# A change to a kernel

A Trainium2 kernel in raw Bass. Each change is traced through the code before it is run; then its result is given, and at the end why.

## The inputs

From the reference program:

~~~python
D_MODEL = 1024
BATCH = 1
SEQ = 1024
DEPTH = 1
CHUNK = 64
D_MIX = D_MODEL
W_GROUP = D_MIX // 4
GMLP_GROUPS = 4
GMLP_DG = W_GROUP // GMLP_GROUPS
GMLP_CHUNK = 128
DSA_HEADS = 4
DSA_HEAD_DIM = W_GROUP // DSA_HEADS
IDX_HEADS = 8
IDX_DIM = 32
DSA_TOPK = 256
DSA_QBLK = 128
POOL_GROUPS = 4
POOL_DG = W_GROUP // POOL_GROUPS
POOL_WINDOWS = (2, 4, 8, 16)
SWA_HEADS = 4
SWA_KV_HEADS = 2
SWA_HEAD_DIM = W_GROUP // SWA_HEADS
SWA_WINDOW = 128
REL_BUCKETS = 32
REL_MAX_DIST = 1024
D_FF = 2816
CONV_WIDTH = 3
EPS = 1e-6
NEG_INF = -1e30
IN_WIDTHS = (2 * W_GROUP,
             W_GROUP, W_GROUP, W_GROUP,
             IDX_HEADS * IDX_DIM, IDX_DIM, IDX_HEADS,
             W_GROUP,
             W_GROUP,
             SWA_KV_HEADS * SWA_HEAD_DIM,
             SWA_KV_HEADS * SWA_HEAD_DIM)
N_IN = (2 * W_GROUP + 3 * W_GROUP + IDX_HEADS * IDX_DIM + IDX_DIM + IDX_HEADS
        + W_GROUP + W_GROUP + 2 * SWA_KV_HEADS * SWA_HEAD_DIM)
def setup_inputs(seed: int = 0) -> dict:
    key = jax.random.key(seed)
    ks = jax.random.split(key, 20)
    def nrm(k, shape, s):
        return jax.random.normal(k, shape, jnp.float32) * s
    return {
        "x": nrm(ks[0], (BATCH, SEQ, D_MODEL), 1.0),
        "c": nrm(ks[1], (BATCH, D_MODEL), 1.0),
        "w_ada": nrm(ks[2], (DEPTH, D_MODEL, 6 * D_MODEL), 0.5 * D_MODEL ** -0.5),
        "b_ada": nrm(ks[3], (DEPTH, 6 * D_MODEL), 0.01),
        "norm1_g": 1.0 + nrm(ks[4], (DEPTH, D_MODEL), 0.02),
        "norm2_g": 1.0 + nrm(ks[5], (DEPTH, D_MODEL), 0.02),
        "w_in": nrm(ks[6], (DEPTH, D_MODEL, N_IN), D_MODEL ** -0.5),
        "gmlp_ws": nrm(ks[7], (DEPTH, GMLP_GROUPS, GMLP_CHUNK, GMLP_CHUNK), GMLP_CHUNK ** -0.5),
        "gmlp_bs": 1.0 + nrm(ks[8], (DEPTH, GMLP_GROUPS, GMLP_CHUNK), 0.02),
        "pool_w": nrm(ks[9], (DEPTH, POOL_GROUPS, POOL_DG, POOL_DG), POOL_DG ** -0.5),
        "pool_scale": 0.5 + nrm(ks[10], (DEPTH, W_GROUP), 0.1),
        "swa_sinks": nrm(ks[11], (DEPTH, SWA_HEADS), 0.5),
        "rel_bias": nrm(ks[12], (REL_BUCKETS, DSA_HEADS + SWA_HEADS), 0.5),
        "mix_out_g": 1.0 + nrm(ks[13], (DEPTH, D_MIX), 0.02),
        "w_out": nrm(ks[14], (DEPTH, D_MIX, D_MODEL), D_MIX ** -0.5),
        "ffn_w_up": nrm(ks[15], (DEPTH, D_MODEL, 2 * D_FF), D_MODEL ** -0.5),
        "ffn_conv_w": nrm(ks[16], (DEPTH, CONV_WIDTH, D_FF), CONV_WIDTH ** -0.5),
        "ffn_conv_b": nrm(ks[17], (DEPTH, D_FF), 0.01),
        "ffn_w_down": nrm(ks[18], (DEPTH, D_FF, D_MODEL), D_FF ** -0.5),
        "final_g": 1.0 + nrm(ks[19], (D_MODEL,), 0.02),
    }
def setup_inputs(seed=0):
    import zlib
    import numpy as np
    out = dict(_drawn_inputs(seed))
    spreads = {}
    factors = {'b_ada': 3.544,
     'norm1_g': 5.956,
     'norm2_g': 8.0,
     'gmlp_bs': 8.0,
     'swa_sinks': 8.0,
     'mix_out_g': 8.0,
     'ffn_conv_b': 8.0,
     'final_g': 2.83}
    for name, (base, spread) in spreads.items():
        noise = np.random.default_rng([zlib.crc32(name.encode()), seed]).standard_normal(out[name].shape)
        drawn = base * np.exp(spread * noise) if base else spread * noise
        out[name] = __import__('jax').numpy.asarray(drawn.astype(out[name].dtype))
    for name, factor in factors.items():
        out[name] = (out[name] * factor).astype(out[name].dtype)
    return out
~~~

## The kernel

This version passes the check below. Parts that the changes do not touch are left out, as marked.

~~~python
from contextlib import ExitStack
import numpy as np
import concourse.bass as bass
from concourse import mybir
F32 = mybir.dt.float32
F32R = mybir.dt.float32r
F16 = mybir.dt.float16
I32 = mybir.dt.int32
U8 = mybir.dt.uint8
ALU = mybir.AluOpType
ACT = mybir.ActivationFunctionType
AX = mybir.AxisListType.X
P = 128
D = 1024
S = 1024
KD = D // P
NBLK = S // P
HALF = 512
HB = HALF // P
# ... lines 20 to 26 left out
HEADS, HD = 4, 64
# ... lines 28 to 47 left out
    at, n = {}, 0
    for b in TOP_BLOCKS:
        at[b] = n
# ... lines 51 to 55 left out
def build(nc, a, out):
    with ExitStack() as ctx:
        def at(name, shape, offset):
            return nc.alloc_sbuf_tensor_at(name, shape, F32, offset=BASE + offset)
        def sem(name):
            return ctx.enter_context(nc.semaphore(name))
        RA, RB, RC, RD, RE, RG, RH = 0, 65536, 98304, 131072, 155648, 163840, 180736
# ... lines 63 to 68 left out
        gm = at("gm", [P, NBLK, 2 * W], RA + 24704)
        gm_sq = at("gm_sq", [P, 2, W], RA + 41088)
        y_hi = at("y_hi", [P, KD, HALF], RA)
        y_lo = at("y_lo", [P, KD, HALF], RA + 16384)
        act_hi = at("act_hi", [P, 8, HALF], RA)
        act_lo = at("act_lo", [P, 8, HALF], RA + 16384)
        x2_of = [at("x2_0", [P, KD, HALF], RA + 32768), at("x2_1", [P, KD, HALF], RD)]
        p_late = at("p_late", [P, 2, 4, P], RA + 28672)
        swa_bias = at("swa_bias", [P, HEADS, 2 * P], RA + 43136)
        swa_bias_in = at("swa_bias_in", [P, HEADS, 2 * P], RC + 24704)
        bias_0 = at("bias_0", [P, HEADS, HALF], RA + 49152)
        logit4 = at("logit4", [P, 4, HALF], RA + 57344)
        conv_in = at("conv_in", [P, 2, 2 + HALF], RA + 49152)
        conv_t = at("conv_t", [P, 2, HALF], RA + 53760)
        act_f = at("act_f", [P, 2, HALF], RA + 57856)
        fin_o = at("fin_o", [P, KD, HALF], RA + 49152)
# ... lines 85 to 94 left out
        h2_lo = at("h2_lo", [P, KD, HALF], RB + 16384)
        sum_x = at("sum_x", [P, S], RB + 8192)
        rms_x = at("rms_x", [P, S], RB + 12288)
# ... lines 98 to 103 stand in the diff
        kiwi_lo = at("kiwi_lo", [64, S], RC + 4096)
        stage = [at("stage_0", [P, S], RC + 24704), at("stage_1", [P, S], RC + 4096),
                 at("stage_2", [P, S], RC + 8192)]
        zc = [at("zc_0", [P, 16 + S], RC + 16384), at("zc_1", [P, 16 + S], RC + 20544)]
        y = at("y", [P, NBLK, D], RC)
# ... lines 109 to 114 left out
        w_ada0 = at("w_ada0", [P, 2, 2, D], RD)
        w_first = [at(f"w_first_{i}", [P, 2, KD, P], o) for i, o in enumerate((RD + 16384, RD + 24576, RG))]
# ... lines 117 to 119 left out
        w_ada1 = at("w_ada1", [P, 2, D], RE)
# ... lines 121 to 128 left out
        fbias = at("fbias", [HEADS * 2, S + P], RG + 4608)
# ... lines 130 to 132 left out
        unread_of = [nc.alloc_sbuf_tensor_at(f"unread_{i}", [P, 2, S], U8, offset=BASE + o)
                     for i, o in enumerate((RC + 28800, RG))]
        junk_late = nc.alloc_sbuf_tensor_at("junk_late", [P, 4, W], U8, offset=BASE + RG + 2048)
        w_raw = at("w_raw", [P, 2, KD, P], RH)
# ... lines 137 to 139 left out
        def small(name, shape):
            t = at(name, shape, small_at[0])
            small_at[0] += -(-4 * int(np.prod(shape[1:])) // 32) * 32
            assert BASE + small_at[0] <= 229344, small_at[0]
            return t
        ident = small("ident", [P, P])
        ws_t = small("ws_t", [P, 4, P])
# ... lines 147 to 152 stand in the diff
        ones = small("ones", [P, P])
        conv_w = small("conv_w", [P, NF, 4])
        gm_b = small("gm_b", [P, 4])
# ... lines 156 to 160 left out
        mod = small("mod", [P, 48])
        scale_g = small("scale_g", [P, 2, KD])
# ... lines 163 to 170 left out
        b_scale = small("b_scale", [P, KD])
# ... lines 172 to 186 left out
        ps = ctx.enter_context(nc.psum_tensor("ps", [P, 8, 512], F32))
        h2_t = (ps[:, 2], ps[:, 3])
        found, bound, keep = (ps[:, 7, 384 + 4 * i:388 + 4 * i] for i in range(3))
# ... lines 190 to 195 stand in the diff
        qk_dram = nc.dram_tensor("qk_dram", (2, 2 * HEADS, HD, S), F32, kind="Internal")
        def backwards(ap):
            *dims, (step, n) = ap.ap
# ... lines 199 to 202 left out
        x_loaded = [sem(f"x_loaded_{i}") for i in range(4)]
        ada_w_first = [sem(f"ada_w_first_{i}") for i in range(KD)]
        ada_w_rest = [sem(f"ada_w_rest_{i}") for i in range(2)]
# ... lines 206 to 211 stand in the diff
        mod_ready = sem("mod_ready")
        bias_row_made = sem("bias_row_made")
        bias_row_out = sem("bias_row_out")
# ... lines 215 to 218 left out
        squares_added = sem("squares_added")
# ... lines 220 to 222 left out
        rms_spread = sem("rms_spread")
        rms_kept = sem("rms_kept")
        y_turned = sem("y_turned")
        norm_scaled = sem("norm_scaled")
# ... lines 227 to 232 stand in the diff
        unit_out = sem("unit_out")
        wi_turned = sem("wi_turned")
# ... lines 235 to 317 left out
        dve_chain = sem("dve_chain")
# ... lines 319 to 327 left out
        def group_bases(h):
            n, f, res = half_base(h) + N_OUT, 0, []
            for g, nf in enumerate(GROUPS):
                res.append((g, nf, n, n + 2 * nf, f))
                n += 2 * nf + KD
                f += nf
# ... lines 334 to 339 stand in the diff
        IDLE_BANK = 5
        BY_POOL = 2
# ... lines 342 to 355 left out
        def w_of(n):
            at_ = {0: 0, 1: 1, N_FIRST: 2}.get(n)
# ... lines 358 to 363 stand in the diff
            return 2 * (b // HB) + b % 2
        def sq_bank(h, g):
# ... lines 366 to 372 left out
                                  qk_dram.ap()[part, 0:HEADS].rearrange("h d s -> d h s")[:, :, P * b:P * b + P]
                                  ).then_inc(q_loaded[b % 2], 16)
# ... lines 375 to 385 stand in the diff
                if i == 0:
                    sp.dma_start(rel[:], a["rel_bias"]).then_inc(rel_loaded, 16)
                    sp.dma_start(onehot[:], a["onehot"]).then_inc(rel_loaded, 16)
            for name, dst in (("b_ada", b_ada), ("norm_g", norm_g), ("ident", ident)):
# ... lines 390 to 411 stand in the diff
            for name, dst in (("mix_g", mix_g), ("fin_g", fin_g), ("conv_w", conv_w), ("gm_b", gm_b),
                              ("ws_t", ws_t), ("pool_c", pool_c)):
                sp.dma_start(dst[:], a[name]).then_inc(params_loaded, 16)
            sp.dma_start(sinks[:], a["sinks"].partition_broadcast(P)).then_inc(params_loaded, 16)
            sp.dma_start(pool_s[:], a["pool_s"].partition_broadcast(P)).then_inc(params_loaded, 16)
            for i in range(4, KD):
                load_ada(i)
# ... lines 419 to 421 left out
            for n in range(ADA_UNIT, N_IN):
                if n == N_FIRST:
                    sp.wait_ge(qi_stored, 64)
                if n >= N_FIRST:
# ... lines 426 to 442 left out
            def loads(first, count, h):
                with sp.Fori(0, count // 2, 1) as i:
                    for j in range(2):
                        sp.wait_ge(w_lo_ready, first + j - 1 + 2 * i)
                        sp.dma_start(w_raw[:, (first + j) % 2], w[first - N_HALF * h + j + 2 * i]
                                     ).then_inc(w_loaded[(first + j) % 2], 16)
# ... lines 449 to 479 left out
            for n in range(N_SEQ, N_SEQ + 2):
                sp.wait_ge(w_lo_ready, n - 1)
                sp.dma_start(w_raw[:, n % 2], w[0]).then_inc(w_loaded[n % 2], 16)
# ... lines 483 to 486 left out
        def _(pool):
            def w_lo_unit(slot, ready, i=None):
                pool.wait_ge(w_hi_ready, ready)
                pool.tensor_tensor(r(w_lo[:, slot]), w_raw[:, slot], w_hi[:, slot],
                                   ALU.subtract).then_inc(w_lo_ready, 1)
            def lo(n):
                hi_t, lo_t = w_of(n)
                raw = w_raw[:, n % 2]
                pool.wait_ge(w_hi_ready, n + 1)
                if n == U_KIWI:
                    raw, hi_t, lo_t = raw[:, :, 64:], hi_t[:, :, 64:], hi_t[:, :, 64:]
                pool.tensor_tensor(r(lo_t), raw, hi_t, ALU.subtract).then_inc(w_lo_ready, 1)
# ... lines 499 to 512 left out
            pool.wait_ge(w_lo_ready, N_FIRST)
# ... lines 514 to 516 left out
            def ada_products(n):
                for c in (16 + 2 * (n - ADA_UNIT), 17 + 2 * (n - ADA_UNIT)):
                    pool.wait_ge(ada_w_rest[c % 2], 16 * (n - ADA_UNIT + 1))
                    t = w_ada1[:, c % 2]
                    pool.tensor_tensor(t, t, cond[:], ALU.mult).then_inc(ada_weighted, 1)
# ... lines 522 to 528 left out
            for n in range(N_FIRST, N_IN):
# ... lines 530 to 538 left out
                if n >= U_POOL:
                    pool.wait_ge(w_lo_ready, n + 2)
                if n == U_POOL:
# ... lines 542 to 546 left out
                    pool.sem_inc(pool_summed, 1)
# ... lines 548 to 554 left out
                elif n == U_POOL + 4:
                    doubled(win_b, 4, win_a, 0)
                    doubled(win_a, 8, win_b, 64)
                    pool.sem_inc(pool_summed, 1)
# ... lines 559 to 562 left out
            pool.sem_inc(pool_ready, 1)
# ... lines 564 to 566 left out
            def masked_bias(I):
# ... lines 568 to 570 left out
                pool.tensor_tensor(bias_e[:, I % 2, 0:P * (b + 1)], backwards(bias_0[:, hd, 0:P * (b + 1)]),
                                   score[:, SC[b]:SC[b] + P * (b + 1)], ALU.add).then_inc(bias_and_mask, 1)
            def late_masked_bias(I):
# ... lines 574 to 578 left out
                pool.tensor_tensor(t, t, backwards(score[:, SC[b]:SC[b] + P * (b + 1)]), ALU.add).then_inc(bias_and_mask, 1)
# ... lines 580 to 587 left out
            for h in range(2):
# ... lines 589 to 601 left out
                for j in range(2):
                    n = nb + N_OUT + j
                    pool.wait_ge(w_hi_ready, n + 1)
                    pool.tensor_tensor(r(up_lo[j][:]), w_raw[:, n % 2], up_hi[:, j], ALU.subtract).then_inc(w_lo_ready, 1)
# ... lines 606 to 638 left out
            pool.wait_ge(rms_kept, 2)
# ... lines 640 to 643 left out
        def _(act):
            def split_hi(slot, ready_sem, ready, used):
# ... lines 646 to 648 left out
                act.activation(r(w_hi[:, slot]), w_raw[:, slot], ACT.Copy).then_inc(w_hi_ready, 1)
            def hi(n):
                rs, rv = raw_ready(n)
# ... lines 652 to 663 stand in the diff
                    act.wait_ge(squares_added, n - 1)
                act.activation(sq_x(n) if n else sum_x[:], x_sb[:, n], ACT.Square, scale=D ** -0.5).then_inc(squares_ready, 1)
# ... lines 666 to 678 stand in the diff
                    act.activation(r(hi_t(g)), h2_t[g % 2], ACT.Identity, bias=bias(g)).then_inc(norm_hi, 1)
                    after(g)
# ... lines 681 to 690 stand in the diff
            def relus(quad):
                for i in range(4 * quad, 4 * quad + 4):
                    n = DOTS[i][2]
# ... lines 694 to 699 left out
            def pool_scale(row, sums, win):
                rows = slice(row, row + 64)
                act.activation(sums[rows, 32:], sums[rows, 32:], ACT.Copy, scale=1.0 / win).then_inc(pool_scaled, 1)
            def v_evac(g):
# ... lines 704 to 706 left out
                act.activation(dst, ps[:, 4 + g % 3].rearrange("p (b c) -> p b c", b=HB), ACT.Copy).then_inc(v_out, 1)
            def stack_queries(b):
                for j, part in enumerate((0, 1, 0)):
# ... lines 710 to 712 left out
            def evac(n):
                act.wait_ge(unit_done, n + 1)
                src = ps[:, bank_of(n):bank_of(n) + 2].rearrange("p b c -> p (b c)")
                f = ACT.Copy
# ... lines 717 to 737 left out
                if U_Q <= n < U_V:
# ... lines 739 to 741 left out
                    act.activation(r(qk_hi[:]), qk_f[:], ACT.Copy).then_inc(qk_hi_ready, 1)
            def ada_sums(n):
                for c in (16 + 2 * (n - ADA_UNIT), 17 + 2 * (n - ADA_UNIT)):
                    act.wait_ge(ada_weighted, c - 15)
                    t = w_ada1[:, c % 2]
                    act.activation(t, t, ACT.Copy, accum_out=ada[:, c:c + 1]).then_inc(ada_rest_summed, 1)
# ... lines 748 to 761 left out
            for j in range(2):
                act.activation(r(ki_st[IDX_DIM * j:IDX_DIM * j + IDX_DIM]), kiwi[0:IDX_DIM], ACT.Copy).then_inc(ki_hi_ready, 1)
# ... lines 764 to 797 left out
            def gate_inputs(b):
                act.wait_ge(gm_turned, b + 1)
                act.activation(gm[:, b], ps[:, 4 + b % 2], ACT.Copy).then_inc(gm_out, 1)
# ... lines 801 to 807 left out
            def swa_probs_back(b, j):
# ... lines 809 to 812 left out
                if b == 0:
                    act.activation(swa_pt[:, j, 1::2], src[:, 1::2], ACT.Copy).then_inc(swa_probs, 1)
                else:
                    act.activation(swa_pt[:, j], src, ACT.Copy).then_inc(swa_probs, 1)
# ... lines 817 to 829 left out
            for h in range(2):
# ... lines 831 to 840 left out
                def probs_back(i, e):
# ... lines 842 to 845 left out
                    act.activation(p_t[:, e, 0:b + 1], ps[:, 1].rearrange("p (h c) -> p h c", h=4)[:, 0:b + 1],
                                   ACT.Copy).then_inc(dsa_probs, 1)
# ... lines 848 to 935 left out
                for i, g in enumerate(Y_ORDER):
                    act.wait_ge(y_turned, KD * h + i + 1)
                    act.activation(r(y_hi[:, g]), ps[:, Y_BANKS[h][i]], ACT.Copy, scale=mix_g[:, g:g + 1]).then_inc(norm_hi, 1)
                def square(g, j, J, q, bank):
                    act.wait_ge(squares_added, q - 1)
                    act.wait_ge(residual_added, J + 3)
                    act.activation(ps[:, bank + j], x2_of[h][:, g], ACT.Square, scale=D ** -0.5).then_inc(squares_ready, 1)
# ... lines 943 to 953 left out
                def split_first_up(j):
                    n = nb + N_OUT + j
                    act.wait_ge(*raw_ready(n))
                    act.activation(r(up_hi[:, j]), w_raw[:, n % 2], ACT.Copy).then_inc(w_hi_ready, 1)
# ... lines 958 to 982 left out
                def conv_input(f, row, u, done=None):
# ... lines 984 to 986 left out
                    act.activation(conv_in[:, u, 0:2], halo[:, row], ACT.Copy).then_inc(halo_in, 1)
                    act.wait_ge(halo_in, f + 1)
                    act.activation(conv_in[:, u, 2:], ps[:, u], ACT.Copy)
                    act.activation(halo[:, row], ps[:, u, HALF - 2:], ACT.Copy).then_inc(halo_out, 1)
# ... lines 991 to 997 left out
                def act_split(f, tile, u):
                    act.wait_ge(act_ready, f + 1)
                    act.activation(r(act_hi[:, tile]), act_f[:, u], ACT.Copy).then_inc(act_hi_ready, 1)
# ... lines 1001 to 1051 left out
            root(4, FIN_BANKS[1])
            for g in range(BY_POOL):
                act.activation(fin_o[:, g], x2_of[1][:, g], ACT.Copy, scale=fin_g[:, g:g + 1]).then_inc(final_scaled, 1)
            act.wait_ge(rms_spread, 6)
            act.activation(sum2[:], ps[:, 6], ACT.Copy).then_inc(rms_kept, 1)
# ... lines 1057 to 1060 left out
        def _(dve):
            def vlink(ins):
                link(dve, dve_chain, ins)
            def add_squares(n0, count, ring, acc):
                for n in range(n0, n0 + count):
                    dve.wait_ge(squares_ready, n + 1)
                    dve.tensor_tensor(acc, acc, ring[:, n % 2], ALU.add).then_inc(squares_added, 1)
                    dve.wait_ge(squares_added, n + 1)
            def root(m, blocks=HB):
                dve.wait_ge(root_ready, m + 1)
                dve.reciprocal(root_r[:, 0:blocks], root_s[:, 0:blocks]).then_inc(root_inverted, 1)
            def ada_tile(i, j):
                dve.wait_ge(ada_w_first[i], 32)
# ... lines 1074 to 1090 stand in the diff
                dve.scalar_tensor_tensor(out=r(h_lo[:, i]), in0=h_t[:, i % 2], scalar=mod[:, i:i + 1], in1=h_hi[:, i],
# ... lines 1092 to 1098 stand in the diff
                dve.tensor_tensor(r(lo_t), raw, hi_t, ALU.subtract).then_inc(w_lo_ready, 1)
            for n in range(1, KD):
                dve.wait_ge(squares_ready, n + 1)
                dve.tensor_tensor(sum_x[:], sum_x[:], sq_x(n), ALU.add).then_inc(squares_added, 2 if n == 1 else 1)
# ... lines 1103 to 1123 stand in the diff
                    ada_tile(i + 1, 0)
                rest(i)
                if i + 1 < KD:
                    ada_tile(i + 1, 1)
            dve.wait_ge(params_loaded, 16 * 8)
            def split_tiles(t0, n0, count, make, lo_t, shift):
# ... lines 1130 to 1132 left out
                for g in range(count):
# ... lines 1134 to 1139 left out
                    dve.scalar_tensor_tensor(out=r(lo_), in0=h2_t[g % 2], scalar=shift(g), in1=hi_,
                                             op0=ALU.add, op1=ALU.subtract).then_inc(norm_lo, 1)
# ... lines 1142 to 1146 left out
            dve.tensor_tensor(kiwi[:], ps[0:64, bank_of(U_KIWI):bank_of(U_KIWI) + 2].rearrange("p b c -> p (b c)"),
                              kiwi_lo[:], ALU.add).then_inc(kiwi_summed, 1)
# ... lines 1149 to 1156 left out
            def accumulate(quad):
                for i in range(4 * quad, 4 * quad + 4):
# ... lines 1159 to 1164 left out
                    else:
                        dve.wait_ge(scores_added, i)
                        dve.scalar_tensor_tensor(out=dst, in0=ps[:, 4 + i % 4, 0:n], scalar=wgt, in1=dst,
                                                 op0=ALU.mult, op1=ALU.add).then_inc(scores_added, 1)
# ... lines 1169 to 1181 left out
            def search():
                for which, blocks in enumerate(SEARCHES):
# ... lines 1184 to 1240 left out
                    dve.sem_inc(masks_ready, 1)
# ... lines 1242 to 1322 left out
            def pool_outputs(half):
                dve.wait_ge(pool_done, half + 1)
                for j in range(2):
                    b = 4 * half + 2 * j
                    ins = dve.tensor_tensor(y[:, b:b + 2, 2 * W:3 * W], ps[:, j].rearrange("p (b c) -> p b c", b=2),
# ... lines 1328 to 1346 left out
            for h in range(2):
# ... lines 1348 to 1434 left out
                if h == 0:
                    for k in range(NBLK + BEHIND + 1):
# ... lines 1437 to 1461 left out
                        if k == 3:
# ... lines 1463 to 1465 left out
                            dve.tensor_tensor(scale_g[:, 1], scale_g[:, 1], norm_g[:, 1], ALU.mult).then_inc(mod_ready, 1)
# ... lines 1467 to 1485 left out
                def column(n, o, bank, gate, q, sq=0):
                    dve.wait_ge(unit_done, n + 1)
                    dve.scalar_tensor_tensor(out=o, in0=ps[:, bank], scalar=gate, in1=o,
                                             op0=ALU.mult, op1=ALU.add).then_inc(residual_added, 1)
                    if q is not None:
                        dve.wait_ge(squares_ready, q[0] + 1)
                        dve.wait_ge(squares_added, q[0])
                        dve.tensor_tensor(sum2[:], sum2[:], ps[:, sq + q[1]], ALU.add).then_inc(squares_added, 1)
# ... lines 1494 to 1515 left out
                else:
                    root(2)
                    vlink(dve.memset(sum2[:], 0.0))
                    for g in range(KD):
                        column(nb + g, x2[:, g], 2 + g % 2, mod[:, 2 * KD + g:2 * KD + g + 1], (s0 - KD + g, g % 2))
                        if g == 0:
                            dve.wait_ge(rms_spread, 3)
                        final_norm(0, g)
                root(1 + 2 * h)
                dve.wait_ge(rms_spread, 2 + 2 * h)
# ... lines 1526 to 1531 left out
                def up(f, w_row, u, done, between=None):
                    dve.wait_ge(conv_in_ready, f + 1)
                    dve.scalar_tensor_tensor(out=ps[:, u], in0=conv_in[:, u, 1:HALF + 1],
                                             scalar=conv_w[:, w_row, 1:2], in1=ps[:, u],
                                             op0=ALU.mult, op1=ALU.add).then_inc(conv_tap_added, 1)
                    dve.wait_ge(conv_tap_added, f + 1)
                    dve.scalar_tensor_tensor(out=ps[:, u], in0=conv_in[:, u, 0:HALF],
                                             scalar=conv_w[:, w_row, 0:1], in1=ps[:, u],
                                             op0=ALU.mult, op1=ALU.add).then_inc(conv_done, 1)
# ... lines 1541 to 1582 left out
            dve.wait_ge(rms_spread, 5)
# ... lines 1584 to 1586 left out
        def _(pe):
            for signal in (halo_in, halo_out, conv_in_ready, conv_done, gelu_ready, act_ready, act_hi_ready, act_lo_ready, conv_tap_added):
                pe.sem_inc(signal, 2)
            pe.sem_inc(residual_added, 2)
            def turn_over(count, bank=IDLE_BANK):
                for _ in range(count):
# ... lines 1593 to 1600 left out
            def row_sums(count, bank, sums, blocks=HB):
                pe.wait_ge(squares_added, count)
                for t in range(blocks):
                    mm = pe.matmul(ps[:, bank, t:t + 1], sums[:, P * t:P * t + P], ones[:, 0:1], start=True, stop=True)
                mm.then_inc(mean_square, 1)
            def spread(m, bank, blocks=HB):
# ... lines 1607 to 1610 left out
                tr.then_inc(rms_spread, 1)
            def warm(count):
                for _ in range(count):
                    pe.matmul(ps[:, 4, 0:P], ones[:], ones[:], start=True, stop=True)
            pe.wait_ge(consts_set, 3)
            warm(16)
            pe.wait_ge(rel_loaded, 32)
# ... lines 1618 to 1635 stand in the diff
                            mm = pe.matmul(ps[:, bank], r(hi_t[:, kk]), r(xl(kk)), start=False,
                                           stop=(n == U_KIWI and kk == KD - 1))
                        for bank, xh, xl in in_parts(n):
                            if n != U_KIWI:
                                mm = pe.matmul(ps[:, bank], r(lo_t[:, kk]), r(xh(kk)), start=False, stop=(kk == KD - 1))
                        if kk == KD - 1:
                            mm.then_inc(unit_done, 1)
            def gemm(slot, nk, parts, ready, *waits, tiles=None, beside=None, first=None, order=None):
                hi_t, lo_t = first or (w_hi[:, slot], w_lo[:, slot])
                pe.wait_ge(w_lo_ready, ready)
                for signal, val in waits:
                    pe.wait_ge(signal, val)
                for i, kk in enumerate(order or range(nk)):
# ... lines 1649 to 1654 left out
                    for bank, xh, xl in parts:
                        mm = pe.matmul(ps[:, bank], r(lo_t[:, kk]), r(xh(kk)), start=False, stop=last_k)
                    if beside and not last_k:
                        beside(kk)
                mm.then_inc(unit_done, 1)
# ... lines 1660 to 1683 left out
            for n in range(N_FIRST, N_IN):
                if n == DOT_UNIT:
                    pe.wait_ge(unit_out, N_FIRST)
                    pe.wait_ge(kiwi_summed, 1)
                    for b in TOP_BLOCKS:
                        mm = pe.matmul(ps[:, 6, 8 * (b - 2):8 * (b - 2) + 8], kiwi[:, P * b:P * b + P],
                                       ident[0:64, WI_COL:WI_COL + IDX_HEADS], start=True, stop=True)
                    mm.then_inc(wi_turned, 1)
# ... lines 1692 to 1712 left out
            def swa_logits(b):
# ... lines 1714 to 1716 left out
                for h in (0, 2, 1, 3):
                    rows = slice(64 * (h // 2), 64 * (h // 2) + 64)
                    mm = pe.matmul(ps[:, 2 + h // 2, 2 * P * (h % 2) + c0:2 * P * (h % 2) + 2 * P],
                                   dq[rows, h % 2, P * b:P * b + P], dk[rows, P * (b - 1) + c0:P * (b + 1)],
                                   start=True, stop=True)
                mm.then_inc(swa_logits_ready, 1)
# ... lines 1723 to 1730 left out
            def swa_values(b):
# ... lines 1732 to 1735 left out
                for h in range(HEADS):
                    for c in cs:
                        mm = pe.matmul(ps[:, 7, HD * h:HD * h + HD],
                                       swa_pt[:, h // 2, 2 * (h % 2) + c], dv[:, b - 1 + c, HD * (h // 2):HD * (h // 2) + HD],
                                       start=(c == cs[0]), stop=(c == 1))
                mm.then_inc(swa_product, 1)
            def pooled(half):
# ... lines 1743 to 1747 left out
                for b in range(4 * half, 4 * half + 4):
                    for t in range(2):
                        at_ = W * (b % 2) + P * t
                        mm = pe.matmul(ps[:, (b // 2) % 2, at_:at_ + P], zc[t][:, 16 + P * b:16 + P * b + P],
                                       pool_w[:, t], start=True, stop=True)
                mm.then_inc(pool_done, 1)
# ... lines 1754 to 1773 left out
            for h in range(2):
                def logits(i):
# ... lines 1776 to 1782 left out
                    for e in range(2):
                        for part in range(2):
                            mm = pe.matmul(ps[:, 4 + e, 0:n], r(q_st[q_place(b)][:, part, 2 * t + e]),
                                           r(k_st[:, 2 * t + e, 0:n]), start=(part == 0), stop=(part == 1))
                        mm.then_inc(dsa_logits_ready, 1)
# ... lines 1788 to 1797 left out
                def values(i, e):
# ... lines 1799 to 1803 left out
                    for t in range(b + 1):
                        mm = pe.matmul(ps[:, 0, HD * hd:HD * hd + HD], p_t[:, e, t],
# ... lines 1806 to 1884 left out
                def late_logits(I):
# ... lines 1886 to 1891 left out
                    for c in range(0, n, 512):
                        w_ = min(512, n - c)
                        for part in range(2):
                            mm = pe.matmul(ps[:, 2 + c // 512, 0:w_], r(q_st[q_place(b)][:, part, hd]),
                                           r(k_st[:, hd, c:c + w_]), start=(part == 0), stop=(part == 1))
                    mm.then_inc(dsa_logits_ready, 1)
# ... lines 1898 to 1905 left out
                def late_values(I, c):
# ... lines 1907 to 1910 left out
                    for t in range(4 * c, min(4 * c + 4, b + 1)):
                        mm = pe.matmul(ps[:, 7, HD * hd:HD * hd + HD], p_late[:, c, t - 4 * c], v[:, t, HD * hd:HD * hd + HD],
                                       start=(t == 0), stop=(t == b))
                    mm.then_inc(late_valued, 1)
                def first_up(nu, F):
                    pe.wait_ge(w_lo_ready, nu + 2)
# ... lines 1917 to 1919 left out
                    for kk in range(KD):
                        pe.wait_ge(norm_lo, n0 + KD + kk + 1)
                        for j, bank in enumerate((0, 4)):
                            pe.matmul(ps[:, bank], r(up_hi[:, j, kk]), r(h2_hi[:, kk]), start=(kk == 0), stop=False)
                            pe.matmul(ps[:, bank], r(up_hi[:, j, kk]), r(h2_lo[:, kk]), start=False, stop=False)
                            mm = pe.matmul(ps[:, bank], r(up_lo[j][:, kk]), r(h2_hi[:, kk]), start=False, stop=(kk == KD - 1))
                            if kk == KD - 1:
                                mm.then_inc(unit_done, 1)
# ... lines 1928 to 1985 left out
    return np.repeat(c, 64, axis=0).astype(np.float32)
# ... lines 1987 to 1992 left out
def weight_units(w_in, w_out, w_up, w_down):
# ... lines 1994 to 1998 left out
    def unit(m):
        return m.reshape(-1, P, P).transpose(1, 0, 2)
# ... lines 2001 to 2003 left out
    index_keys = np.pad(w_in[:, 1536:1576], ((0, 0), (0, 24)))
    units = (tiles(1280, 2) + [np.concatenate([index_keys, index_keys], axis=1)] + tiles(512, 2) + tiles(768, 2) + tiles(1024, 2)
# ... lines 2006 to 2011 left out
    for nf in GROUPS:
# ... lines 2013 to 2015 left out
        if nf < KD:
            rows = np.concatenate([rows, np.zeros((P * (KD - nf), D), np.float32)], axis=0)
        units += [unit(rows[:, P * j:P * j + P]) for j in range(KD)]
        f0 += nf
    return np.ascontiguousarray(np.stack(units))
def kernel(x, c, w_ada, b_ada, norm1_g, norm2_g, w_in, gmlp_ws, gmlp_bs, pool_w, pool_scale,
# ... lines 2022 to 2025 left out
    def by_feature(vec):
        return np.asarray(vec).reshape(-1, P).T
    arrays = {
# ... lines 2029 to 2034 stand in the diff
        "conv_w": np.stack([by_feature(t) for t in (*np.asarray(ffn_conv_w)[0], np.asarray(ffn_conv_b)[0])], axis=2),
        "gm_b": np.asarray(gmlp_bs)[0].T,
        "ident": np.eye(P, dtype=np.float32),
        "ws_t": np.asarray(gmlp_ws)[0].transpose(2, 0, 1),
        "pool_w": pool_blocks(np.asarray(pool_w)[0]),
        "pool_c": pool_counts(),
        "sinks": np.asarray(swa_sinks)[0],
        "pool_s": np.asarray(pool_scale)[0],
        "rel_bias": np.asarray(rel_bias),
        "onehot": bias_onehot(),
        "fin_g": by_feature(np.asarray(final_g)),
        "w": weight_units(np.asarray(w_in)[0], np.asarray(w_out)[0], np.asarray(ffn_w_up)[0],
                          np.asarray(ffn_w_down)[0]),
    }
    arrays = {n: np.ascontiguousarray(v) for n, v in arrays.items()}
    nc = bacc.Bacc("TRN2", target_bir_lowering=False, num_devices=1)
    ins = {n: nc.dram_tensor(f"in_{n}", v.shape, F32, kind="ExternalInput").ap() for n, v in arrays.items()}
    out = nc.dram_tensor("out", (D, S), F32, kind="ExternalOutput").ap()
    build(nc, ins, out)
    res = run_bass_kernel_spmd(nc, [{f"in_{n}": v for n, v in arrays.items()}], core_ids=[0])
    return np.ascontiguousarray(res.results[0]["out"].T).reshape(1, S, D)
~~~

## The check

Each version is built for the chip and then run in the instruction-level simulator with its race detector on. The run must end, and the outputs must be finite and agree with the reference within bounds. A version can fail by a data race, a semaphore race, a deadlock, NaN or inf, wrong values, a read of memory that it has not written, or a refusal by the build. The simulator fills memory that was never written with NaN and refuses most reads of bytes that still belong to an earlier tile. The race detector takes semaphore waits and drains, with what follows from them, as order. Queue order serves between TensorE's matmuls and transposes, except in the row-tile case below; on another engine it does not order a compute instruction's write after an earlier compute instruction's read, whatever the distance. It also counts as data races, when nothing orders them, two engines on one PSUM bank and 32-partition quadrant, reads included; two matmuls from different row tiles of one tiling mode into one bank and quadrant; and two Pool instructions in which different Q7 cores both read or both write the same 16 partitions, the cores being counted from each operand's start partition. A wait on an engine's compute instruction covers its earlier compute instructions. Most reads of SBUF or PSUM bytes last written under another tensor's name are refused, padding included.

## Change 1, to the kernel above

~~~diff
--- before.py
+++ after.py
@@ -98,6 +98,8 @@
         h_t = at("h_t", [P, 2, S], RB)
         junk = at("junk", [P, 4, W], RB)
         cond = at("cond", [P, D], RB + 28672)
+        w_raw_late = [at(f"w_raw_late_{i}", [P, KD, P], RA + o) for i, o in enumerate((28672, 61440))]
+        w_ada_t = [[at(f"w_ada_t_{i}_{j}", [P, KD, P], RA + 16384 + 4096 * i + 32768 * j) for j in range(2)] for i in range(2)]
         x_sb = at("x_sb", [P, KD, S], RC)
         za_t = at("za_t", [P, 4, S], RC)
         kiwi = at("kiwi", [64, S], RC)
@@ -147,6 +149,7 @@
         pool_s = small("pool_s", [P, W])
         pool_c = small("pool_c", [P, 2, 16])
         b_ada = small("b_ada", [P, 48])
+        c_col = small("c_col", [P, KD])
         norm_g = small("norm_g", [P, 2, KD])
         mix_g = small("mix_g", [P, KD])
         fin_g = small("fin_g", [P, KD])
@@ -190,6 +193,7 @@
         found_bound = ps[:, 7, 384:392]
         def r(ap):
             return ap.bitcast(F32R)
+        c_dram = nc.dram_tensor("c_dram", (P, KD), F32, kind="Internal")
         f_dram = nc.dram_tensor("f_dram", (8, S + P), F32, kind="Internal")
         bias_rows = bass.AP(tensor=f_dram, offset=0, ap=[[1, P], [S + P, HEADS], [1, HALF]])
         qi_dram = nc.dram_tensor("qi_dram", (2, IDX_HEADS, IDX_DIM, S), F32, kind="Internal")
@@ -206,6 +210,12 @@
         consts_set = sem("consts_set")
         c_loaded = sem("c_loaded")
         cond_ready = sem("cond_ready")
+        cond_stored = sem("cond_stored")
+        cond_loaded = sem("cond_loaded")
+        ada_t_loaded = [sem(f"ada_t_loaded_{i}") for i in range(2)]
+        ada_dotted = sem("ada_dotted")
+        ada_read = sem("ada_read")
+        shift_ready = sem("shift_ready")
         ada_summed = sem("ada_summed")
         ada_weighted = sem("ada_weighted")
         ada_rest_summed = sem("ada_rest_summed")
@@ -227,6 +237,7 @@
         norm_hi = sem("norm_hi")
         norm_lo = sem("norm_lo")
         w_loaded = [sem(f"w_loaded_{i}") for i in range(2)]
+        w_late_loaded = [sem(f"w_late_loaded_{i}") for i in range(2)]
         w_hi_ready = sem("w_hi_ready")
         w_lo_ready = sem("w_lo_ready")
         unit_done = sem("unit_done")
@@ -334,6 +345,8 @@
             return res
         N_SEQ = N_IN + 2 * N_HALF
         N_FIRST = 4
+        ADA_BY_PE = 2
+        ADA_BANKS = ((6, 5), (7, 7))
         DOT_UNIT = 5
         DOT_STEPS = len(DOTS) // IDX_HEADS
         FIN_BANKS = (4, 0)
@@ -358,6 +371,8 @@
             if at_ is None:
                 return w_hi[:, n % 2], w_lo[:, n % 2]
             return w_first[at_][:, 0], w_first[at_][:, 1]
+        def raw_of(n):
+            return w_raw_late[n - 2] if n in (2, 3) else w_raw[:, n % 2]
         def bank_of(n):
             return 2 * (n if n < N_FIRST else n % 2)
         def q_place(b):
@@ -375,11 +390,13 @@
         def sq_x(n):
             return ps[:, 2 * (n % 2):2 * (n % 2) + 2].rearrange("p b c -> p (b c)")
         def raw_ready(n):
-            return w_loaded[n % 2], 16 * (n // 2 + 1)
+            if n in (2, 3):
+                return w_late_loaded[n - 2], 16
+            return w_loaded[n % 2], 16 * (n // 2 + (n < 2))
         block = ctx.enter_context(nc.Block())
         @block.sync
         def _(sp):
-            sp.dma_start(cond[:], a["c"].partition_broadcast(P)).then_inc(c_loaded, 16)
+            sp.dma_start(c_col[:], a["c"].rearrange("(p k) -> p k", k=KD)).then_inc(c_loaded, 16)
             xs = a["x"].rearrange("(k p) s -> p k s", p=P)
             for i in range(4):
                 sp.dma_start(x_sb[:, 2 * i:2 * i + 2], xs[:, 2 * i:2 * i + 2]).then_inc(x_loaded[i], 16)
@@ -390,22 +407,29 @@
                 sp.dma_start(dst[:], a[name]).then_inc(first_params_loaded, 16)
             w = a["w"].rearrange("u p k c -> u p (k c)")
             def load(n):
-                if n >= 2:
+                if n >= N_FIRST:
                     sp.wait_ge(w_lo_ready, n - 1)
-                sp.dma_start(w_raw[:, n % 2], w[n]).then_inc(w_loaded[n % 2], 16)
+                sp.dma_start(raw_of(n)[:] if n in (2, 3) else raw_of(n), w[n]).then_inc(raw_ready(n)[0], 16)
             wa = a["w_ada"].rearrange("(c p) d -> p c d", p=P)
             def load_ada(i):
-                if i >= 2:
-                    sp.wait_ge(ada_summed, 2 * (i - 1))
+                if i >= ADA_BY_PE + 2:
+                    sp.wait_ge(ada_summed, 2 * (i - ADA_BY_PE - 1))
                 for j in range(2):
                     sp.dma_start(w_ada0[:, i % 2, j], wa[:, KD * j + i]).then_inc(ada_w_first[i], 16)
+            def load_ada_t(i):
+                for j in (1, 0):
+                    sp.dma_start(w_ada_t[i][j][:], a["w_ada_t"][i, j]).then_inc(ada_t_loaded[i], 16)
+            sp.wait_ge(cond_ready, 1)
+            sp.dma_start(c_dram.ap(), c_col[:]).then_inc(cond_stored, 16)
+            load_ada_t(0)
             load(0)
             load(1)
-            load_ada(0)
-            load_ada(1)
-            load_ada(2)
+            load_ada_t(1)
             load(2)
             load(3)
+            sp.wait_ge(cond_stored, 16)
+            sp.dma_start(cond[:], c_dram.ap().rearrange("p k -> (p k)").partition_broadcast(P)).then_inc(cond_loaded, 16)
+            load_ada(2)
             load_ada(3)
             sp.wait_ge(bias_row_out, 1)
             sp.dma_start(f_dram.ap(), fbias[:]).then_inc(bias_row_stored, 16)
@@ -652,12 +676,12 @@
                 act.wait_ge(rs, rv)
                 if n > N_FIRST:
                     act.wait_ge(unit_done, n - 1)
-                act.activation(r(w_of(n)[0]), w_raw[:, n % 2], ACT.Copy).then_inc(w_hi_ready, 1)
+                act.activation(r(w_of(n)[0]), raw_of(n)[:] if n in (2, 3) else raw_of(n), ACT.Copy).then_inc(w_hi_ready, 1)
             def hi_in(n, i, step=2):
                 rs, rv = raw_ready(n)
                 split_hi(n % 2, rs, rv + 8 * step * i, n - 1 + step * i)
             act.wait_ge(c_loaded, 16)
-            act.activation(cond[:], cond[:], ACT.Silu).then_inc(cond_ready, 1)
+            act.activation(c_col[:], c_col[:], ACT.Silu).then_inc(cond_ready, 1)
             for n in range(KD):
                 act.wait_ge(x_loaded[n // 2], 16)
                 if n >= 3:
@@ -666,13 +690,11 @@
             def root(m, bank, blocks=HB):
                 act.wait_ge(mean_square, m + 1)
                 act.activation(root_s[:, 0:blocks], ps[:, bank, 0:blocks], ACT.Sqrt, bias=eps[:]).then_inc(root_ready, 1)
+            act.wait_ge(bias_row_made, 1)
+            act.activation(fbias[:].rearrange("p (a b) -> p a b", a=3), ps[0:8, 5:8, 0:384], ACT.Copy).then_inc(bias_row_out, 1)
+            root(0, 2, NBLK)
             hi(0)
             hi(1)
-            root(0, 2, NBLK)
-            act.wait_ge(rms_spread, 1)
-            act.activation(rms_x[:], ps[:, 0:2].rearrange("p b c -> p (b c)"), ACT.Copy).then_inc(rms_kept, 1)
-            act.wait_ge(bias_row_made, 1)
-            act.activation(fbias[:].rearrange("p (a b) -> p a b", a=3), ps[0:8, 5:8, 0:384], ACT.Copy).then_inc(bias_row_out, 1)
             def split_tiles(t0, n0, count, hi_t, bias, after):
                 for g in range(count):
                     act.wait_ge(norm_scaled, t0 + g + 1)
@@ -681,10 +703,14 @@
             def h_tile(g):
                 act.wait_ge(norm_scaled, g + 1)
                 act.activation(r(h_hi[:, g]), h_t[:, g % 2], ACT.Identity, bias=mod[:, g:g + 1]).then_inc(norm_hi, 1)
+            act.wait_ge(shift_ready, 1)
             h_tile(0)
+            act.activation(rms_x[:], ps[:, 0:2].rearrange("p b c -> p (b c)"), ACT.Copy).then_inc(rms_kept, 1)
             hi(2)
             hi(3)
             for g in range(1, KD):
+                if g == KD - 1:
+                    act.wait_ge(w_lo_ready, N_FIRST)
                 h_tile(g)
             act.wait_ge(bias_row_stored, 16)
             hi(N_FIRST)
@@ -1074,17 +1100,25 @@
                 t, c = w_ada0[:, i % 2, j], KD * j + i
                 dve.scalar_tensor_tensor(out=t, in0=t, scalar=1.0, in1=cond[:], op0=ALU.mult, op1=ALU.mult,
                                          accum_out=ada[:, c:c + 1]).then_inc(ada_summed, 1)
+            def scale_from_pe(i):
+                dve.wait_ge(ada_dotted, 3 * i + 1)
+                vlink(dve.scalar_tensor_tensor(out=scale_g[:, 0, i:i + 1], in0=ps[:, ADA_BANKS[i][1], 1:2],
+                                               scalar=b_scale[:, i:i + 1], in1=norm_g[:, 0, i:i + 1],
+                                               op0=ALU.add, op1=ALU.mult))
+            def shift_from_pe(i):
+                dve.wait_ge(ada_dotted, 2 * i + 2)
+                dve.tensor_tensor(mod[:, i:i + 1], ps[:, ADA_BANKS[i][0], 0:1], b_ada[:, i:i + 1], ALU.add).then_inc(shift_ready, 1)
             def shift_scale(i):
-                dve.wait_ge(ada_summed, 2 * i + 2)
+                dve.wait_ge(ada_summed, 2 * (i - ADA_BY_PE) + 2)
                 dve.tensor_tensor(mod[:, i:i + 1], ada[:, i:i + 1], b_ada[:, i:i + 1], ALU.add)
                 vlink(dve.scalar_tensor_tensor(out=scale_g[:, 0, i:i + 1], in0=ada[:, KD + i:KD + i + 1],
                                                scalar=b_scale[:, i:i + 1], in1=norm_g[:, 0, i:i + 1],
                                                op0=ALU.add, op1=ALU.mult))
-            def scaled(i):
+            def scaled(i, rms=rms_x[:]):
                 if i >= 2:
                     dve.wait_ge(norm_lo, i - 1)
                     dve.wait_ge(norm_hi, i - 1)
-                dve.scalar_tensor_tensor(out=h_t[:, i % 2], in0=x_sb[:, i], scalar=scale_g[:, 0, i:i + 1], in1=rms_x[:],
+                dve.scalar_tensor_tensor(out=h_t[:, i % 2], in0=x_sb[:, i], scalar=scale_g[:, 0, i:i + 1], in1=rms,
                                          op0=ALU.mult, op1=ALU.mult).then_inc(norm_scaled, 1)
             def rest(i):
                 dve.wait_ge(norm_hi, i + 1)
@@ -1092,7 +1126,7 @@
                                          op0=ALU.add, op1=ALU.subtract).then_inc(norm_lo, 1)
             def first_lo(n):
                 hi_t, lo_t = w_of(n)
-                raw = w_raw[:, n % 2]
+                raw = raw_of(n)[:] if n in (2, 3) else raw_of(n)
                 dve.wait_ge(w_hi_ready, n + 1)
                 if n == U_KIWI:
                     raw, hi_t, lo_t = raw[:, :, 64:], hi_t[:, :, 64:], hi_t[:, :, 64:]
@@ -1103,21 +1137,27 @@
                 dve.wait_ge(squares_added, n + 1)
             dve.wait_ge(first_params_loaded, 16 * 3)
             vlink(dve.tensor_scalar(b_scale[:], b_ada[:, KD:2 * KD], 1.0, None, ALU.add))
-            dve.wait_ge(cond_ready, 1)
-            ada_tile(0, 0)
-            ada_tile(0, 1)
             root(0, NBLK)
-            shift_scale(0)
+            scale_from_pe(0)
             first_lo(0)
-            dve.wait_ge(rms_kept, 1)
-            scaled(0)
+            dve.wait_ge(rms_spread, 1)
+            scaled(0, ps[:, 0:2].rearrange("p b c -> p (b c)"))
+            shift_from_pe(0)
             first_lo(1)
             rest(0)
+            scale_from_pe(1)
+            shift_from_pe(1)
+            dve.wait_ge(shift_ready, 2)
+            dve.sem_inc(ada_read, 1)
+            dve.wait_ge(rms_kept, 1)
+            scaled(1)
             first_lo(2)
-            ada_tile(1, 0)
             first_lo(3)
-            ada_tile(1, 1)
-            for i in range(1, KD):
+            rest(1)
+            dve.wait_ge(cond_loaded, 16)
+            ada_tile(2, 0)
+            ada_tile(2, 1)
+            for i in range(ADA_BY_PE, KD):
                 shift_scale(i)
                 scaled(i)
                 if i + 1 < KD:
@@ -1618,18 +1658,34 @@
             for i in range(3):
                 last = pe.matmul(ps[0:8, 5 + i, 0:384], rel[:], onehot[:, 384 * i:384 * i + 384], start=True, stop=True)
             last.then_inc(bias_row_made, 1)
-            warm(10)
+            for n in range(3, KD):
+                pe.wait_ge(squares_added, n)
+                warm(3)
+            def ada_dot(i, j):
+                pe.wait_ge(ada_t_loaded[i], 32)
+                for k in range(KD):
+                    mm = pe.matmul(ps[:, ADA_BANKS[i][j], j:j + 1], w_ada_t[i][j][:, k], c_col[:, k:k + 1],
+                                   start=(k == 0), stop=(k == KD - 1))
+                mm.then_inc(ada_dotted, 1)
             row_sums(KD, 2, sum_x, NBLK)
-            warm(2)
+            pe.wait_ge(bias_row_out, 1)
+            pe.wait_ge(cond_ready, 1)
+            ada_dot(0, 1)
             spread(0, 0, NBLK)
-            warm(16)
-            pe.wait_ge(bias_row_out, 1)
+            ada_dot(0, 0)
+            ada_dot(1, 1)
+            ada_dot(1, 0)
+            warm(4)
             def first_units():
                 for kk in range(KD):
                     pe.wait_ge(norm_lo, kk + 1)
                     for n in range(N_FIRST):
                         if kk == 0:
                             pe.wait_ge(w_lo_ready, n + 1)
+                            if n == 0:
+                                pe.wait_ge(rms_kept, 1)
+                            if n == 2:
+                                pe.wait_ge(ada_read, 1)
                         hi_t, lo_t = w_of(n)
                         for bank, xh, xl in in_parts(n):
                             pe.matmul(ps[:, bank], r(hi_t[:, kk]), r(xh(kk)), start=(kk == 0), stop=False)
@@ -2029,6 +2085,8 @@
         "x": np.asarray(x)[0].T,
         "c": np.asarray(c)[0],
         "w_ada": np.asarray(w_ada)[0].T,
+        "w_ada_t": np.stack([np.stack([np.asarray(w_ada)[0][:, D * j + P * i:D * j + P * i + P].reshape(P, KD, P)
+                                       for j in range(2)]) for i in range(2)]),
         "b_ada": by_feature(np.asarray(b_ada)[0]),
         "norm_g": np.stack([by_feature(np.asarray(norm1_g)[0]), by_feature(np.asarray(norm2_g)[0])], axis=1),
         "mix_g": by_feature(np.asarray(mix_out_g)[0]),
~~~

### Trace

1. The diff, hunk by hunk.
- New SBUF: `w_raw_late` at RA+28672 and RA+61440; `w_ada_t[i][j]` at RA+16384+4096i+32768j; small `c_col` [128,8].
- New DRAM `c_dram`; new semaphores `cond_stored`, `cond_loaded`, `ada_t_loaded`, `ada_dotted`, `ada_read`, `shift_ready`, `w_late_loaded`.
- `ADA_BANKS = ((6, 5), (7, 7))`, `raw_of`, new `raw_ready`.
- SP: loads `c_col`, stores it to `c_dram`, reloads it broadcast into `cond`; units 2 and 3 go to `w_raw_late`.
- ACT: Silu on `c_col`; the `fbias` copy moves up; the `rms_x` copy moves after `h_tile(0)`; new waits on `shift_ready` and `w_lo_ready`.
- DVE: `scale_from_pe`, `shift_from_pe`; `scaled(0)` reads PSUM banks 0 and 1.
- PE: `warm(3)` loop, four `ada_dot` groups, waits on `rms_kept` and `ada_read`.
- Host: `w_ada_t`.

2. Layout. Each new tile is 8·128·4 = 4096 bytes. Relative to RA: `w_ada_t` at 16384, 49152, 20480, 53248; `w_raw_late` at 28672 and 61440 (ends at 65536 = RB). The six are disjoint. What lines 63 to 68 place in RA is left out. `c_col` adds 32 bytes; the total cannot be formed.

3. The `ada_dot` values. `c_col[p,k] = c[8p+k]`; `reshape(P, KD, P)` gives row 8p+k at `[p,k]`, so the eight matmuls sum over all 1024 rows. Flattening `c_dram` as `(p k)` restores the order of `c`. j=0 is the shift, j=1 the scale, as `c = KD * j + i` has it. The indices agree.

4. `ada_dotted` and banks. PE order: (0,1) → 1, bank 5 column 1; (0,0) → 2, bank 6 column 0; (1,1) → 3, bank 7 column 1; (1,0) → 4, bank 7 column 0. The Trainium skill, PSUM — Partial Sum Buffer, states that matmuls start and complete in program order. `scale_from_pe` waits 1 and 4, `shift_from_pe` 2 and 4. Could DVE read bank 7 while PE writes it? Both bank 7 reads wait for 4. The `start` of (1,0) clears bits, not data, and (1,1) is finished. The `fbias` read of banks 5 to 7 precedes the dots through `pe.wait_ge(bias_row_out, 1)`. Unit 2 begins banks 4 and 5 after `ada_read`, which follows `dve.wait_ge(shift_ready, 2)`; unit 3 on banks 6 and 7 comes behind it. Closed.

5. Banks 0 and 1. PE `spread(0, 0)` writes them; DVE `scaled(0)` waits `rms_spread` 1. ACT's `rms_x` copy lost its wait on `rms_spread`. Is it ordered against PE and against DVE's read of the same banks? `h_tile(0)` waits `norm_scaled` 1, the completion of `scaled(0)`, before it. PE overwrites bank 0 after `rms_kept` 1; DVE's `scaled(1)` reads `rms_x` after the same wait. All three engines are ordered here.

6. Bank 2. `root(0, 2)` on ACT reads it after `mean_square` 1. Unit 1 writes it behind `rms_kept` 1, from a later ACT instruction, which covers the Sqrt. The squares in banks 0 to 3 are consumed before `row_sums` waits `squares_added` 8 (2 + 6·1 = 8).

7. `mod` and `scale_g`. ACT `h_tile(0)` waits `shift_ready` 1. DVE `rest(0)` reads `mod[:,0]` after `norm_hi` 1, which follows it. `h_tile(1)` waits `norm_scaled` 2 from `scaled(1)`, behind `shift_ready` 2. `scale_g` goes through `vlink`, which calls `link`, whose body is left out.

8. Weight load counts. `w_loaded[0]`: unit 0 → 16, unit 4 → 32; `16*(4//2+0)` = 32. Unit 5: 32, unit 6: 48. Unit 0: `16*(0+1)` = 16. `hi_in` and `split_first_up` take `raw_ready`. Whether lines 958 to 982 or 1001 to 1051 hold a count of `w_loaded` without it is left out. Could two loads be in flight on `w_loaded[0]`? `load(4)` waits `w_lo_ready` 3, after unit 0 was consumed.

9. `w_raw` reuse. `load(4)` overwrites slot 0 after `w_lo_ready` 3, from `first_lo(2)`, which covers `first_lo(0)` and, through `w_hi_ready` 3, `hi(0)`. `load(5)` waits 4. Neither write can meet an unfinished read.

10. `ada_summed`. Tiles now start at i=2: 2 after tile 2, 4 after tile 3, 12 after tile 7 (earlier 16). `load_ada(4)` waits 2·1 = 2 and reuses slot 0 of tile 2; `load_ada(7)` waits 8, the end of tile 5 in slot 1. `shift_scale(2)` waits 2, `shift_scale(7)` waits 12. Does another wait still ask for 16? None is printed; lines 499 to 512, 514 to 516 and 419 to 421 are left out.

11. `cond`. It is now written only by the SP DMA, after `cond_stored` 16, itself after `cond_ready`. DVE waits `cond_loaded` 16. Pool's `ada_products` reads `cond` after `ada_w_rest`. SP issues those loads after `load_ada(4..7)`, whose waits on `ada_summed` follow DVE's wait on `cond_loaded`; the line that issues them is left out, but `for i in range(4, KD)` stands before the `ADA_UNIT` loop. That chain orders the Pool read. `cond` at RB+28672 is written no later than its readers. `c_col` is read by the store DMA and PE together, reads only, in SBUF.

12. RA reuse. Can `h_hi` or `h_lo` overwrite a new tile still unread? Their offsets are left out. The holes point to rows of 4096 bytes: row 7 at 28672 and 32768+28672 = 61440, rows 4 and 5 at 16384, 20480 and +32768. If so: `h_tile(7)` waits `w_lo_ready` 4, which covers `first_lo(2)`, `first_lo(3)` and both `hi`; `rest(7)` follows `norm_hi` 8. `h_tile(4)` waits `norm_scaled` 5, behind DVE's wait `ada_dotted` 4, so PE's reads of `w_ada_t` are done. The printed waits fit that layout.

13. Deadlock. ACT: squares, `bias_row_made` (PE needs only `rel_loaded`), `root`, `hi(0)`, `hi(1)`, `shift_ready`. PE waits `squares_added` 3..7, 8, then `bias_row_out`, which ACT gives before `root`. `spread` needs `root_inverted` from DVE's `root`, which precedes `scale_from_pe(0)`. DVE `first_lo(0)` needs `hi(0)`, which needs no DVE step. `rest(0)` needs `h_tile(0)`: `shift_ready` 1 and `norm_scaled` 1 come earlier. `first_lo(2)` needs `hi(2)`, after the `rms_x` copy, free of `scaled(1)`. `rest(1)` needs `h_tile(1)`, after `hi(3)`. SP waits `cond_ready` and `cond_stored` only before `load_ada(2)`. No cycle forms.

14. Warm matmuls on bank 4. `warm(4)` follows the dots; no other engine touches bank 4 in this phase, and unit 2 starts with `start=True`.

15. Operands. `scaled(0)` has one PSUM tensor input, as does each of the new DVE instructions; the Trainium skill, PSUM — Partial Sum Buffer, allows at most one. The fp32 matmul with one moving column has both operands in SBUF from partition 0 and a 4-byte output. The `c_dram` broadcast repeats only its source.

16. `h_t` slots. `scaled(2)` waits `norm_lo` 1 and `norm_hi` 1 before slot 0; `scaled(3)` waits 2. These waits are unchanged and still match. `first_lo` increments `w_lo_ready` 1 to 4 in DVE order.

17. Weighing. No printed line shows a fault. The riskiest new access is ACT's `rms_x` copy of banks 0 and 1 beside DVE's read of them, closed by `act.wait_ge(norm_scaled, g + 1)` in `h_tile(0)`; next is the RA overlay, closed for `w_raw_late` by `act.wait_ge(w_lo_ready, N_FIRST)`. The remaining risk lies in left-out counts and offsets. The version is expected to pass.

Verdict before the run: it passes the check (chance of passing: 72 in 100).

### Result

The version passed the check. It also gave the right result on a Trainium2 chip.

## Why change 1 passed

A near version failed with a data race:

~~~text
PsumBankConflict: PSUM bank conflict (core 0): DVE READ(ps) and the earlier PE WRITE(ps) both use PSUM bank 7, partitions 0-31, and nothing orders them: the earlier instruction is PE instruction #82 and engine DVE is only synchronized with PE instructions through #74.
Prior Instruction I-6085 :  PE Matmult out=[dt.float32@ps_set+3584:[[4096, 128], [1, 1]]] in=[dt.float32@c_col_143_set+7:[[8, 128], [1, 1]], dt.float32@w_ada_t_1_0_94_set+896:[[1024, 128], [1, 128]]] start_tensor_calc=False stop_tensor_calc=True tile_size=(128, 128) tile_position=(0, 0)  update:S[ada_dotted]++1
[cut]
~~~

From that version to this one:

~~~diff
--- before.py
+++ after.py
@@ -1102,5 +1102,5 @@
                                          accum_out=ada[:, c:c + 1]).then_inc(ada_summed, 1)
             def scale_from_pe(i):
-                dve.wait_ge(ada_dotted, 2 * i + 1)
+                dve.wait_ge(ada_dotted, 3 * i + 1)
                 vlink(dve.scalar_tensor_tensor(out=scale_g[:, 0, i:i + 1], in0=ps[:, ADA_BANKS[i][1], 1:2],
                                                scalar=b_scale[:, i:i + 1], in1=norm_g[:, 0, i:i + 1],
~~~

The tightest spot is PSUM bank 7. `ADA_BANKS[1]` is `(7, 7)`, so both dot groups of tile 1 land there. PE issues `ada_dot(0, 1)`, `(0, 0)`, `(1, 1)`, `(1, 0)`, taking `ada_dotted` to 1, 2, 3, 4.

The deciding rule is the check's and stands in the Trainium skill, PSUM — Partial Sum Buffer: two engines on one bank and quadrant collide even at different columns, so a guard goes by bank, not by address.

The near version waited `2 * i + 1`, which is 3 at i=1. That covers column 1, the data `scale_from_pe(1)` reads, but not `ada_dot(1, 0)`, still writing column 0. The message names that write: I-6085 reads `w_ada_t_1_0`, writes `ps_set+3584` (7·512, bank 7 column 0) and increments `ada_dotted`. DVE was synchronized through PE #74, and #82 is eight matmuls later, one group of KD = 8. The DVE instruction is cut from the message; the counts point to `scale_from_pe(1)`, since it is the printed DVE read of bank 7 that waited for 3, `shift_from_pe(1)` waits for 4, and its wait is the only changed line.

`dve.wait_ge(ada_dotted, 3 * i + 1)` gives 4 at i=1, after both groups, and still 1 at i=0, where the remaining dots write banks 6 and 7, not bank 5. No chip result is shown for the near version. This version gave the right result on the chip.

The trace in hindsight. Step 4 decided it: it asked whether DVE could read bank 7 during a PE write and closed with "Both bank 7 reads wait for 4", the very wait the near version lacked. Step 13 was wrong in two details that do not change its conclusion: PE also waits `consts_set` 3 before it gives `bias_row_made`, and `hi(0)` stands behind ACT's `root`, which needs DVE's earlier `squares_added` 8 by way of `mean_square`.

Step 17 ranked the `rms_x` copy and the RA overlay as riskiest and omitted bank 7, where the near version failed. Step 12 rested on guessed offsets of `h_hi` and `h_lo`; steps 2, 7, 8, 10 and 11 rested partly on left-out lines. The pass settles those doubts for the check: the RA overlay, the small-tile space, any unprinted `w_loaded` or `ada_summed` count, `vlink`, and the order of Pool's `cond` read.

To carry over. When a change puts two matmul groups into different columns of one PSUM bank and quadrant, and PE does not wait for another engine's read of the first before it issues the second, check that the read waits for the count that follows the last group so issued into that bank, not only the group whose data it reads.
